# A change to a kernel

A Trainium2 kernel in raw Bass. Each change is traced through the code before it is run; then its result is given, and at the end why.

## The inputs

From the reference program:

~~~python
D_MODEL = 1024
BATCH = 1
SEQ = 512
DEPTH = 2
N_MEM = 256
EPS = 1e-6
HEAD_DIM = 128
RET_HEADS = D_MODEL // (2 * HEAD_DIM)
RET_DK = HEAD_DIM
RET_DV = HEAD_DIM
RET_CHUNK = 128
ROPE_BASE = 10000.0
HG_HEADS = D_MODEL // (2 * HEAD_DIM)
HG_DK = HEAD_DIM
HG_DV = HEAD_DIM
HG_CHUNK = 64
F_FLOOR = 1e-6
DSA_HEADS = D_MODEL // HEAD_DIM
DSA_HD = HEAD_DIM
DSA_BRANCHES = ((128, 1), (512, 4), (2048, 16))
DSA_BLOCK = 128
REL_BUCKETS = 32
REL_MAX_DIST = 2048
XA_HEADS = 4
XA_HD = D_MODEL // XA_HEADS
D_FF = ((8 * D_MODEL // 3 + 127) // 128) * 128
CONV_W = 3
N_EVEN = (DEPTH + 1) // 2
N_ODD = DEPTH // 2
EV_SIZES = (RET_HEADS * RET_DK, RET_HEADS * RET_DK, RET_HEADS * RET_DV, RET_HEADS * RET_DV,
            HG_HEADS * HG_DK, HG_HEADS * HG_DK, HG_HEADS * HG_DV, HG_HEADS * HG_DV)
EV_IN = sum(EV_SIZES)
EV_OUT = RET_HEADS * RET_DV + HG_HEADS * HG_DV
OD_IN = 3 * DSA_HEADS * DSA_HD
OD_OUT = DSA_HEADS * DSA_HD
CTX_LEN = 256
GRID_W = 64
A_GROUPS = 4
def setup_inputs(seed=0):
    out = dict(first_inputs(seed))
    for name, value in second_inputs(seed + 1).items():
        if name != "x":
            out[name + "_2"] = value
    return out
def setup_inputs(seed=0):
    import zlib
    import numpy as np
    out = dict(_drawn_inputs(seed))
    spreads = {}
    factors = {'ev_ret_norm_g': 4.965,
     'ev_hg_norm_g': 4.69,
     'od_q_norm_g': 8.0,
     'od_k_norm_g': 8.0,
     'xa_norm_g': 8.0,
     'xa_mem_norm_g': 8.0,
     'xa_q_norm_g': 8.0,
     'xa_k_norm_g': 8.0,
     'ffn_conv_b': 6.347,
     'norm_mix_w_2': 3.115,
     'norm_ffn_w_2': 3.083,
     'ab_sgu_norm_w_2': 8.0,
     'ab_sgu_b_2': 8.0,
     'ab_rel_bias_2': 8.0,
     'cd_decay_w_fwd_2': 4.219,
     'cd_decay_b_fwd_2': 22.373,
     'cd_decay_w_bwd_2': 3.999,
     'cd_decay_b_bwd_2': 22.876,
     'cd_head_norm_w_2': 8.0}
    for name, (base, spread) in spreads.items():
        noise = np.random.default_rng([zlib.crc32(name.encode()), seed]).standard_normal(out[name].shape)
        drawn = base * np.exp(spread * noise) if base else spread * noise
        out[name] = jnp.asarray(drawn.astype(out[name].dtype))
    for name, factor in factors.items():
        out[name] = (out[name] * factor).astype(out[name].dtype)
    return out
~~~

## The kernel

This version passes the check below. Parts that the changes do not touch are left out, as marked.

~~~python
from contextlib import ExitStack
import numpy as np
import concourse.bass as bass
from concourse import mybir
F32 = mybir.dt.float32
F32R = mybir.dt.float32r
I32 = mybir.dt.int32
ALU = mybir.AluOpType
ACT = mybir.ActivationFunctionType
AX = mybir.AxisListType
P = 128
D = 1024
KD = D // P
SEQ = 512
SIDE = 256
# ... lines 16 to 22 left out
KF = D_FF // P
# ... lines 24 to 109 left out
class Kernel:
# ... lines 111 to 152 left out
        self.slot_of, self.before_in_slot, self.last_in_slot, self.turn = [], [], {}, 0
# ... lines 154 to 160 left out
        self.chunk_used, self.bank_free, self.h_ready, self.loads, self.begun = {}, {}, {}, [], []
# ... lines 162 to 210 left out
        before = self.whole[-1] if self.whole else None
# ... lines 212 to 215 left out
        elif before in self.sevens:
# ... lines 217 to 234 left out
    def piece(self, c, i):
        at = (self.home_of[c] + i) % 8 * KQ * P
        return [x[:].rearrange("p a b -> p (a b)")[:, at:at + KQ * P].rearrange("p (k n) -> p k n", k=KQ)
                for x in (self.w_hi, self.w_lo)]
# ... lines 239 to 265 left out
    def stream(self, sp, end):
        while self.issued < min(end + RING, len(self.chunks)):
            i = self.issued
            before = self.before_in_slot[i]
            if self.slot_of[i] >= RING:
                if i >= end:
                    break
                if before is not None:
                    sp.wait_ge(*self.chunk_used[before])
            elif before is not None:
                sp.wait_ge(self.split_lo, self.lo_end[before])
            at = 0
            for src in self.chunks[i][2]:
                n = src.shape[-1]
                sp.dma_start(self.raw_chunk(i)[:, :, at:at + n], src).then_inc(self.landed[self.slot_of[i]], 16)
                at += n
            self.issued += 1
# ... lines 283 to 285 left out
    def hi_until(self, act, end):
        while self.next_hi < min(end, len(self.chunks)):
            c = self.next_hi
            self.next_hi += 1
            if self.nth[c] is None:
                continue
            assert c not in self.sevens
            self.wait_landed(act, c)
            self.wait_free(act, c)
            for half in self.halves(c):
                act.copy(self.split_chunk(c)[0][:, half], self.raw_chunk(c)[:, half]).then_inc(self.split_hi, 1)
    def lo_until(self, dve, end):
        while self.next_lo < min(end, len(self.chunks)):
            c = self.next_lo
            self.next_lo += 1
            if self.nth[c] is None:
                continue
            assert c not in self.sevens
            hi, lo = self.split_chunk(c)
            for x, half in enumerate(self.halves(c)):
                dve.wait_ge(self.split_hi, self.hi_end[c] - 1 + x)
                ins = dve.tensor_tensor(lo[:, half], self.raw_chunk(c)[:, half], hi[:, half].bitcast(F32), ALU.subtract)
            ins.then_inc(self.split_lo, 1)
# ... lines 309 to 316 left out
    def join(self, eng, *engines, entry=None):
        entry = self.entry if entry is None else entry
        for e in engines:
            for mark in entry.get(e, ()):
                eng.wait_ge(*mark)
        for mark, seen in self.loads:
            if eng not in seen:
                eng.wait_ge(*mark)
                seen.append(eng)
# ... lines 326 to 331 left out
def split_products(pe, out, w, x, first, last, more=False):
# ... lines 333 to 345 left out
    def up(self, by):
        self.total += by
        if self.engine != "dma":
            self.k.latest[self.lane][self.engine] = (self.handle, self.total)
        return self.handle, by
# ... lines 351 to 355 left out
        for e, mark in k.latest[x].items():
            k.entry.setdefault(e, []).append(mark)
    k.loads, k.begun = [x for x in k.loads if len(x[1]) < 4] + k.begun, []
# ... lines 359 to 379 left out
    def up(self, by):
        return self.shared.up(by)
# ... lines 382 to 429 left out
PLAIN = 2
def weight_plan(k):
    I, first = k.ins, {}
    def begin(name):
        first[name] = len(k.chunks)
# ... lines 435 to 470 left out
        gate, up = I["ffn_w_in"][l][:, 0:D_FF], I["ffn_w_in"][l][:, D_FF:2 * D_FF]
# ... lines 472 to 503 left out
    before = lambda g, who: sum(owner(x) == who for x in range(g))
# ... lines 505 to 538 left out
def norm_transpose(k, name, tiles, scale, shift, end):
# ... lines 540 to 553 left out
    s_sq, s_root, s_rstd, s_xn, s_xn_act, s_tr_x, s_tr_side, s_hi, s_full, s_full_act, s_lo = stage_sems(
# ... lines 555 to 560 left out
    full = lambda g: (s_full_act if by_act(g) else s_full)(count(g))
# ... lines 562 to 566 left out
    def _(act):
# ... lines 568 to 576 left out
        def fill(g):
# ... lines 578 to 585 left out
            ins.then_inc(*s_full_act.up(1))
        def high(g):
            kk, part = groups[g]
            dst = k.hi[:, kk, place_of(g)]
            if shift or g >= KD:
                act.wait_ge(*full(g))
                act.copy(dst, value(g)).then_inc(*s_hi.up(1))
# ... lines 593 to 628 left out
    def _(pe):
        seen = set()
        def turn(g, ts):
            kk, part = groups[g]
            for t in ts:
                if t not in seen:
                    seen.add(t)
                    for mark in normed.get(t, ()):
                        pe.wait_ge(*mark)
# ... lines 638 to 647 left out
        for g in range(KD, len(groups)):
            k.wait_bank(pe, 4 + (g - KD) // 2)
            turn(g, tiles[TX:]).then_inc(*s_tr_side.up(1))
        for g in range(nx):
            turn(g, late).then_inc(*s_tr_x.up(1))
        for g in range(nx, KD):
            pe.wait_ge(*s_lo(g - nx + 1))
            turn(g, early + late).then_inc(*s_tr_x.up(1))
# ... lines 656 to 666 left out
def begin_loads(k, sp, loads, s_loaded):
    if loads:
        k.join(sp, "pe", "dve", "act", "pool")
    for dst, src in loads:
        sp.dma_start(dst, src).then_inc(*s_loaded.up(16))
    if loads:
        k.loading(s_loaded(16 * len(loads)))
def token_spans(a, b):
    return [(max(a, lo), min(b, hi)) for lo, hi in ((0, SEQ), (SEQ, ALL)) if min(b, hi) > max(a, lo)]
def project_feature(k, name, first, cols, dst, tokens, act_fn=None, scale=None, loads=(), flow=True, lane=None,
# ... lines 677 to 684 left out
    before = lambda g, who: sum(owner(x) == who for x in range(g))
# ... lines 686 to 695 left out
    def _(sp):
        if loads:
            s_loaded, = stage_sems(k, name, "dma:loaded")
            begin_loads(k, sp, loads, s_loaded)
        k.stream(sp, first + n)
    def multiply(pe):
# ... lines 702 to 705 left out
        for mark in hold() if hold else ():
            pe.wait_ge(*mark)
# ... lines 708 to 784 left out
def project_rows(k, name, first, ncols, kt, tiles, evac, evac_on="both", y=None, loads=(), square=False, flow=True,
# ... lines 786 to 793 left out
    before = lambda g, who: sum(owner(x) == who for x in range(g))
# ... lines 795 to 803 left out
    s_loaded = stage_sems(k, name, "dma:loaded")[0] if loads else None
# ... lines 805 to 875 left out
    def low_parts(dve):
        link = None if lane else Chain(dve, s_chain)
        for i in range(n + 2):
            yield max(0, i - 1) * nt / nk
            if i == 2:
                if loads:
                    dve.wait_ge(*s_loaded(16 * len(loads)))
            if i >= 2:
                take_out("dve", dve, i - 2, link)
            if i < n and new_y(i):
# ... lines 886 to 888 left out
                dve.tensor_tensor(k.lo[:, r, 0:w_tok], y(q * KQ, size(q)), k.hi[:, r, 0:w_tok].bitcast(F32),
                                  ALU.subtract).then_inc(*s_y_lo.up(1))
# ... lines 891 to 896 left out
def project_token(k, name, first, ncols, dst, tiles, act_fn=None, loads=(), scaled=None, **where):
# ... lines 898 to 903 left out
def twin_norms(k, lane, heads, gates, sq, factors, gates_ready):
# ... lines 905 to 909 left out
    sums = k.ps[:, 0:4, :]
# ... lines 911 to 914 left out
    def _(pe):
# ... lines 916 to 920 left out
        def squares(which):
            for h in range(n):
                pe.wait_ge(*s_sq(n * which + h + 1))
                pe.matmul(sums[:, h], k.ones[:], sq[:, h % 2], start=True, stop=True).then_inc(*s_sums.up(1))
# ... lines 925 to 934 left out
    def _(act):
        k.join(act, "pe", "dve", "act", "pool")
        for which, x in enumerate(heads):
# ... lines 938 to 944 left out
            act.activation(factors[which], sums, ACT.Ln, scale=1.0 / P, bias=k.eps[:, 0:1]).then_inc(*s_rr.up(1))
# ... lines 946 to 948 left out
        def open_gates(which):
            for mark in gates_ready[which]:
                act.wait_ge(*mark)
# ... lines 952 to 956 left out
        act.copy(hi, hq).then_inc(*s_y_hi.up(1))
# ... lines 958 to 960 left out
    def _(dve):
# ... lines 962 to 981 left out
        dve.tensor_tensor(lo, hq, hi.bitcast(F32), ALU.subtract).then_inc(*s_y_lo.up(1))
# ... lines 983 to 989 left out
def split_part(k, name, src, slot):
# ... lines 991 to 993 left out
    def _(act):
        k.join(act, "pe", "dve", "act", "pool")
        act.copy(hi, src).then_inc(*s_y_hi.up(1))
    @k.block.vector
    def _(dve):
        dve.wait_ge(*s_y_hi(1))
        dve.tensor_tensor(lo, src, hi.bitcast(F32), ALU.subtract).then_inc(*s_y_lo.up(1))
# ... lines 1001 to 1013 left out
def out_project(k, name, first, y, kt, gate=None, loads=(), early=(), flow=False, tiles=tuple(range(TX)),
# ... lines 1015 to 1031 left out
    s_loaded = stage_sems(k, name, "dma:loaded")[0] if loads else None
# ... lines 1033 to 1089 left out
    def side_norms(act):
        for mark in others:
            act.wait_ge(*mark)
# ... lines 1093 to 1101 left out
    def _(act):
        k.join(act, "pe", "dve", "act", "pool")
        for q in range(nk):
            if y is not None and q >= len(early):
                if q >= 2:
                    act.wait_ge(*s_used(2 * (q - 1)))
                act.copy(k.hi[:, slots(q), span], y(q * KQ, size(q))[:, :, span]).then_inc(*s_y_hi.up(1))
            if sides and q == nk - 1:
                side_norms(act)
            if ahead and q == 1:
                act.copy(first_x[0], y(0, KQ)[:, :, 0:SEQ]).then_inc(*s_ahead_hi.up(1))
# ... lines 1113 to 1125 left out
        if not sides:
            for mark in others:
                act.wait_ge(*mark)
# ... lines 1129 to 1155 left out
    def _(dve):
        link = Chain(dve, s_chain)
        for q in range(nk):
            if y is not None and q >= len(early):
                dve.wait_ge(*s_y_hi(fresh(q)))
                dve.tensor_tensor(k.lo[:, slots(q), span], y(q * KQ, size(q))[:, :, span],
                                  k.hi[:, slots(q), span].bitcast(F32), ALU.subtract).then_inc(*s_y_lo.up(1))
            if ahead and q == 1:
                dve.wait_ge(*s_ahead_hi(1))
                dve.tensor_tensor(first_x[1], y(0, KQ)[:, :, 0:SEQ], first_x[0].bitcast(F32),
                                  ALU.subtract).then_inc(*s_ahead_lo.up(1))
# ... lines 1167 to 1170 left out
        if loads:
            dve.wait_ge(*s_loaded(16 * len(loads)))
# ... lines 1173 to 1201 left out
class Turn:
    def __init__(self, k, name, part, l, which, bank, value, xn):
        mark = "" if part == "x" else "_side"
# ... lines 1205 to 1209 left out
        self.s_tr, self.s_full, self.s_full_act, self.s_hi, self.s_lo = stage_sems(
# ... lines 1211 to 1224 left out
    def full(self, g):
        return self.s_full_act(g + 1) if self.part == "side" else (self.s_full_act if g % 2 else self.s_full)(g // 2 + 1)
    def scalar(self, act, gs):
        for g in gs:
            for x in (g, g + 1) if g % 2 == 0 else ():
                if self.by_act(x):
# ... lines 1231 to 1234 left out
                    act.activation(self.value(x), self.bank(x), ACT.Identity, scale=scale,
                                   bias=shift).then_inc(*self.s_full_act.up(1))
            act.wait_ge(*self.full(g))
            act.copy(self.k.hi[:, g, self.span], self.value(g)).then_inc(*self.s_hi.up(1))
    def vector(self, dve, gs):
        for g in gs:
# ... lines 1241 to 1247 left out
            dve.tensor_tensor(self.k.lo[:, g, self.span], self.value(g), self.k.hi[:, g, self.span].bitcast(F32),
                              ALU.subtract).then_inc(*self.s_lo.up(1))
    def ready(self):
        return {(g, self.part): self.s_lo(g + 1) for g in range(KD)}
class SideNorm:
# ... lines 1253 to 1257 left out
        self.turn = Turn(k, name, "side", l, which,
                         lambda g: k.ps[:, banks[g // 2 % 2], g % 2 * SIDE:(g % 2 + 1) * SIDE],
                         (lambda g: values[:, g, SEQ:ALL]) if values is not None else lambda g: rows[:, 4 + g % 4, 0:SIDE],
                         lambda t, g: rows[:, 4 * t + g // 2, SEQ + g % 2 * P:SEQ + (g % 2 + 1) * P])
# ... lines 1262 to 1270 left out
    def scalar(self, act, step):
# ... lines 1272 to 1286 left out
        else:
            self.turn.scalar(act, range(4 * step - 4, 4 * step))
    def vector(self, dve, step):
# ... lines 1290 to 1293 left out
        else:
            self.turn.vector(dve, range(4 * step - 4, 4 * step))
class Fetched:
# ... lines 1297 to 1303 left out
    def load_main(self, sp, q):
        r = self.of(q)
        if q > 1:
            sp.wait_ge(*self.s_main(16 * (q - 1)))
        sp.dma_start(self.main(q), self.rows[r, :, 0:SEQ].rearrange("m p n -> p m n")).then_inc(*self.s_main.up(16))
    def load_side(self, sp, q):
        r = self.of(q)
        if q:
            sp.wait_ge(*self.s_side(16 * q))
        sp.dma_start(self.side(q), self.rows[r, :, SEQ:ALL].rearrange("m p n -> p m n")).then_inc(*self.s_side.up(16))
# ... lines 1314 to 1319 left out
def out_both(k, name, first, side_first, y, kt, gate, loads, l, which, early=(), values=None, fetched=None):
# ... lines 1321 to 1330 left out
    s_sq, s_root, s_xn_act, s_sums, s_rstd, s_xn = stage_sems(
        k, name, "act:sq", "act:root", "act:xn_act", "dve:sums", "dve:rstd", "dve:xn")
    s_loaded, = stage_sems(k, name, "dma:loaded")
# ... lines 1334 to 1336 left out
    turn = Turn(k, name, "x", l, which, lambda g: k.ps[:, main_banks[TX + g % 4], :],
                (lambda g: values[:, g, 0:SEQ]) if values is not None else lambda g: rows[:, 8 + g % 4, 0:SEQ],
                lambda t, g: rows[:, 2 * t + g // 4, g % 4 * P:(g % 4 + 1) * P])
    halves, sums, rstd = k.stat[:, 16:24], k.stat[:, 0:TX], k.stat[:, 8:8 + TX]
# ... lines 1341 to 1347 left out
    main_rows = fetched.main if fetched else lambda q: y(q * KQ, size(q))[:, :, 0:SEQ]
    side_rows = fetched.side if fetched else lambda q: y(q * KQ, size(q))[:, :, SEQ:ALL]
    block = k.block
    for i in range(n):
        k.chunk_used[first + i] = s_used(i + 1) if i < n - 2 else used_main(i % 2, TX - 1)
        k.chunk_used[side_first + i] = s_side_used(i + 1) if i < n - 2 else used_side(i % 2, TS - 1)
    turned_at = {3: range(0, 4), 5 if nk == 2 else 8: range(4, 8)}
# ... lines 1355 to 1368 stand in the diff
            for q in range(nk - 2):
                k.stream(sp, side_first + 2 * q)
                sp.wait_ge(*s_side_lo(q + 1))
                fetched.load_side(sp, q + 2)
        k.stream(sp, side_first + n)
    @block.tensor
    def _(pe):
# ... lines 1376 to 1395 left out
        for q in range(nk):
            pe.wait_ge(*s_side_lo(q + 1))
            for c in range(2):
# ... lines 1399 to 1401 left out
                for s in range(TS):
# ... lines 1403 to 1410 left out
                    turn.tensor(pe, turned_at.get(2 * i + s, ()))
    @block.scalar
    def _(act):
# ... lines 1414 to 1421 left out
        def side_high(q):
            if q >= 2:
                act.wait_ge(*s_side_used(2 * (q - 1)))
            if fetched:
                act.wait_ge(*fetched.s_side(16 * (q + 1)))
            act.copy(k.hi[:, slots(q), SEQ:ALL], side_rows(q)).then_inc(*s_side_hi.up(1))
        for q in range(nk):
            if q >= len(early):
                if q >= 2:
                    act.wait_ge(*s_used(2 * (q - 1)))
                if fetched:
# ... lines 1433 to 1438 stand in the diff
        for t in range(TX):
            square(0, t)
        for t in range(TX - 1):
            square(1, t)
        k.hi_until(act, side_first + 3)
        square(1, TX - 1)
        act.wait_ge(*s_sums(1))
        act.activation(rstd, sums, ACT.Sqrt, scale=1.0 / D, bias=k.eps[:, 0:1]).then_inc(*s_root.up(1))
# ... lines 1447 to 1450 left out
        for i in range(n):
            if i % 2 == 0 and i // 2 + 1 < nk:
                side_high(i // 2 + 1)
            turn.scalar(act, taken(i))
            k.hi_until(act, side_first + i + 3)
    @block.vector
    def _(dve):
        link = Chain(dve, s_chain)
        def side_low(q):
            dve.wait_ge(*s_side_hi(q + 1))
            dve.tensor_tensor(k.lo[:, slots(q), SEQ:ALL], side_rows(q),
                              k.hi[:, slots(q), SEQ:ALL].bitcast(F32), ALU.subtract).then_inc(*s_side_lo.up(1))
# ... lines 1463 to 1469 left out
                evac("dve", dve, c, TX + s, k.ps[:, side_bank(c, s), :], link).then_inc(*s_side_added.up(1))
        for q in range(nk):
            if q >= len(early):
                dve.wait_ge(*s_y_hi(fresh(q)))
# ... lines 1474 to 1479 stand in the diff
        add(0, range(TX))
        k.lo_until(dve, side_first + 1)
        add(1, range(TX - 1))
        k.lo_until(dve, side_first + 2)
        add(1, (TX - 1,))
        dve.wait_ge(*s_sq(2 * TX))
        dve.tensor_tensor(sums, halves[:, 0:TX], halves[:, TX:2 * TX], ALU.add).then_inc(*s_sums.up(1))
        k.lo_until(dve, side_first + 3)
# ... lines 1488 to 1492 left out
        for i in range(n):
            if i % 2 == 0 and i // 2 + 1 < nk:
                side_low(i // 2 + 1)
            turn.vector(dve, taken(i))
            if i == n - 2:
                add_sides(0)
            k.lo_until(dve, side_first + i + 3)
# ... lines 1500 to 1503 left out
    for g in range(4):
        k.bank_free[main_banks[TX + g]] = turn.s_lo(5 + g)
    k.h_ready = turn.ready()
    side = SideNorm(k, name, l, which, s_side_added, rows, (6, 7), values)
    k.h_ready.update(side.turn.ready())
    k.squared, k.normed = set(), {}
    return side
class Scales:
    def __init__(self, k, name, after, banks):
        self.k, self.after, self.banks, self.seen = k, after, banks, []
# ... lines 1514 to 1518 left out
    def tensor(self, pe, g):
# ... lines 1520 to 1530 left out
        for i, b in enumerate(self.banks):
# ... lines 1532 to 1551 left out
class Memory:
    def __init__(self, k, name, side, gain, squares, total, scale, after, banks):
        self.k, self.side, self.gain, self.squares, self.total, self.scale = k, side, gain, squares, total, scale
        self.after, self.banks, self.seen = after, banks, []
# ... lines 1556 to 1598 left out
    def vector(self, dve, i):
        k = self.k
        if i == 2:
            k.join(dve, "pe", "dve", "act", "pool", entry=self.entry)
            for kk in range(KD):
                dve.wait_ge(*self.s_hi(kk + 1))
                dve.scalar_tensor_tensor(self.tile(kk, 1), k.MT[:, kk], self.gain(kk), self.tile(kk, 0).bitcast(F32),
                                         ALU.mult, ALU.subtract).then_inc(*self.s_lo.up(1))
# ... lines 1607 to 1616 left out
class Columns:
# ... lines 1618 to 1624 left out
    def high(self, act, m):
# ... lines 1626 to 1631 left out
    def low(self, dve, m):
# ... lines 1633 to 1635 left out
        dve.scalar_tensor_tensor(lo, k.XT[:, m], self.gain(m), hi.bitcast(F32), ALU.mult,
                                 ALU.subtract).then_inc(*self.s_lo.up(1))
# ... lines 1638 to 1647 left out
def out_columns(k, name, first, quarters, home, gain, loads=(), flow=True):
# ... lines 1649 to 1653 left out
    s_loaded = stage_sems(k, name, "dma:loaded")[0] if loads else None
# ... lines 1655 to 1668 left out
    def _(pe):
# ... lines 1670 to 1672 left out
        for q in range(nk):
            seen = []
            for c in range(2):
                k.wait_split(pe, first + 2 * q + c)
                w = k.split_chunk(first + 2 * q + c)
                for m in range(KQ * c, KQ * c + KQ):
                    if q == 0:
                        k.wait_bank(pe, m)
                    for j, (pair, mark) in enumerate(tiles(q)):
                        if mark[1] not in seen:
                            seen.append(mark[1])
                            pe.wait_ge(*mark)
# ... lines 1685 to 1691 left out
    def _(act):
        k.join(act, "pe", "dve", "act", "pool")
        for q in range(nk):
            if q in fresh:
# ... lines 1696 to 1698 left out
                act.copy(k.slots[:, at[0]:at[0] + len(at), 0, :], src).then_inc(*s_y_hi.up(1))
# ... lines 1700 to 1707 left out
    def _(dve):
        k.join(dve, "pe", "dve", "act", "pool")
        for q in range(nk):
            if q in fresh:
# ... lines 1712 to 1714 left out
                dve.tensor_tensor(lo, src, hi.bitcast(F32), ALU.subtract).then_inc(*s_y_lo.up(1))
# ... lines 1716 to 1727 left out
def head_norm(k, name, heads, w, dim, gain, scale_log=None, center=False, gate=None, sq=None, rr=None, ready=None,
# ... lines 1729 to 1764 left out
    def _(act):
# ... lines 1766 to 1771 left out
        for n4 in range(nh // 4):
            for h in range(4 * n4, 4 * n4 + 4):
                if center:
                    act.wait_ge(*s_centered(h + 1))
                for mark in ready(h) if ready else ():
                    act.wait_ge(*mark)
# ... lines 1778 to 1795 left out
        if gate and not gated:
            k.share("act", 1)
            for mark in gate_ready or ():
                act.wait_ge(*mark)
# ... lines 1800 to 1950 left out
def attention_across(k, name, units, nk, scores, table, v_of, chunks, bufs, first, ready, values, homes):
# ... lines 1952 to 1971 left out
    def _(pe):
# ... lines 1973 to 1982 left out
        def mix(u):
            h, it = units[u]
            pe.wait_ge(*s_pt(u + 1))
            for mark in values if u == 0 else ():
                pe.wait_ge(*mark)
# ... lines 1988 to 2015 left out
    def _(dve):
# ... lines 2017 to 2034 left out
        def low(h):
            for c in range(chunks):
                m = chunks * h + c
                dve.wait_ge(*s_hi(m + 1))
                dve.tensor_tensor(k.slots[:, homes[m], 1, :], k.ps[:, obank(h, c), :],
                                  k.slots[:, homes[m], 0, :].bitcast(F32), ALU.subtract).then_inc(*s_lo.up(1))
# ... lines 2041 to 2050 left out
    def _(act):
        def copy_pt(u):
# ... lines 2053 to 2055 left out
            act.copy(PT[:, u % 2, 0:nb(u), :].rearrange("p a b -> p (a b)"), tbank(u)).then_inc(*s_pt.up(1))
        def high(h):
            act.wait_ge(*s_pv(TX * h + TX))
            for c in range(chunks):
                act.copy(k.slots[:, homes[chunks * h + c], 0, :], k.ps[:, obank(h, c), :]).then_inc(*s_hi.up(1))
# ... lines 2061 to 2085 left out
def attention_pairs(k, name, units, wide, scores, table, v_of, out_of, bufs, end=0):
# ... lines 2087 to 2198 left out
    def _(act):
        def copy_pt(u, g):
# ... lines 2201 to 2203 left out
            act.copy(PT[:, u % 2, 4 * g:4 * g + 4].rearrange("p a b -> p (a b)"), tbank(u, g)).then_inc(*s_pt.up(1))
# ... lines 2205 to 2214 left out
        def sums(p):
# ... lines 2216 to 2218 left out
            act.copy(recips[:, p % 2, 0:per * P], k.ps[:, 7, 0:per * P]).then_inc(*s_recips.up(1))
        for u in range(n + 4):
            if u >= 4 and (u - 3) % per == 0:
                sums((u - 3) // per - 1)
            if wide and u < n:
# ... lines 2224 to 2226 left out
                act.copy(both(L[:, u % 2], ALL)[:, :, SEQ:ALL], xbanks(u)).then_inc(*s_side.up(1))
# ... lines 2228 to 2233 left out
def turn(k, name, O, nf, tiles, dst, end=0):
# ... lines 2235 to 2254 left out
def setup(k):
    I = k.ins
    s_cols, s_loaded, s_filled, *s_x = stage_sems(k, "setup", "dma:cols", "dma:loaded", "dve:filled",
# ... lines 2258 to 2262 left out
    def _(sp):
# ... lines 2264 to 2268 left out
        sp.dma_start(k.perms[:], I["ident"]).then_inc(*s_loaded.up(16))
# ... lines 2270 to 2396 left out
def hgrn_core(k, q, key, lf, v, y, consts, bufs):
# ... lines 2398 to 2403 left out
    s_exp, s_turned_out, s_out, s_scored, s_turned, s_kv, s_mixed, s_cleared = stage_sems(
# ... lines 2405 to 2520 left out
    def _(dve):
# ... lines 2522 to 2550 left out
        def mark(h):
# ... lines 2552 to 2627 left out
def early_loads(k, name, loads):
    s_loaded, = stage_sems(k, name, "dma:loaded")
# ... lines 2630 to 2685 left out
def memory_attention(k, W, l):
# ... lines 2687 to 2725 left out
    mixed = attention_across(k, f"xa{l}", units, lambda it: SIDE, scores, None,
# ... lines 2727 to 2740 left out
def conv_ffn(k, W, l):
# ... lines 2742 to 2772 left out
    def _(pe):
        def mod_blocks(four):
            for x in range(4):
                k.wait_landed(pe, block_chunk(4 * four + x))
            for mark in k.conditions_ready if four == 0 else ():
                pe.wait_ge(*mark)
# ... lines 2779 to 2828 left out
    def _(act):
        k.hi_until(act, chunk(0) + 1)
        done = 0
        for m in range(KF + 1):
            while done < 12 and MOD_AT[done] < 2 * m:
# ... lines 2834 to 2836 left out
                act.copy(rows[:, done % 2], bank(done)).then_inc(*s_rows.up(1))
# ... lines 2838 to 2846 left out
            if 10 <= m < 10 + KQ:
                act.wait_ge(*s_product(m - 9))
                act.copy(part[0][:, m - 10], act_t[:, m - 10]).then_inc(*s_y_hi.up(1))
# ... lines 2850 to 2854 left out
    def _(dve):
# ... lines 2856 to 2865 left out
        for m in range(KF + 1):
# ... lines 2867 to 2895 left out
            if 10 <= m < 10 + KQ:
                x = m - 10
                dve.wait_ge(*s_y_hi(x + 1))
                dve.tensor_tensor(part[1][:, x], act_t[:, x], part[0][:, x].bitcast(F32), ALU.subtract).then_inc(*s_y_lo.up(1))
# ... lines 2900 to 2918 left out
def odd_mixer(k, W):
# ... lines 2920 to 2956 left out
    mixed = attention_across(k, "od", units, lambda it: (it + 1) * P,
# ... lines 2958 to 2971 left out
    loads = [(g[:, i].rearrange("p (k n) -> p k n", k=KD),
              bass.AP(r.tensor, r.offset + (4 * l + 2 * which) * D + i * P, [[0, P], [2 * P, KD], [1, P]])) for i in range(2)]
# ... lines 2974 to 3051 left out
def ab_mixer(k, W):
# ... lines 3053 to 3067 left out
    low, high = (0, 1), (2, 3, 4, 5, 6, 7)
# ... lines 3069 to 3092 left out
    gate, loads = gate_tables(k, A, 0, 0)
    return out_both(k, "abo", W["mix_out0"], W["mix_out0_side"], lambda kk, n: y[:, kk:kk + n, :], KD, gate, loads, 0, 1,
                    values=k.full_rows())
def fourier(k, y, part, tab, chan, gg, ft, lane, banks):
# ... lines 3097 to 3124 left out
    def take_out(act):
        for x, (over, i) in enumerate(steps):
# ... lines 3127 to 3130 left out
            act.copy(gg[:, i % 4] if over == "time" else y[:, i], bank(x)).then_inc(*s_out.up(1))
        yield n
        act.wait_ge(*s_out(n))
        act.copy(part[0], y).then_inc(*s_out.up(1))
    def low_parts(dve):
        yield n
        dve.wait_ge(*s_out(n + 1))
        dve.tensor_tensor(part[1], y, part[0].bitcast(F32), ALU.subtract).then_inc(*s_lo.up(1))
# ... lines 3139 to 3143 left out
def gla_decay(k, al, a_low, decw, tmp, span):
# ... lines 3145 to 3157 left out
    def _(dve):
# ... lines 3159 to 3163 left out
        for m in range(4):
            dve.wait_ge(*s_log(m + 5))
            dve.scalar_tensor_tensor(al[:, m], al[:, m], 0.0, tmp[:, m], ALU.min, ALU.subtract).then_inc(*s_sum.up(1))
# ... lines 3167 to 3198 left out
def gla_core(k, qk, cum, v, consts, bufs, entry, end):
    now, later = consts
    grown, kd, kdT, qe, ke, states, first = bufs
# ... lines 3202 to 3208 left out
    s_exp, s_turned_out, s_out, s_turned, s_kv, s_scored, s_mixed = stage_sems(
# ... lines 3210 to 3220 left out
    def _(pe):
        k.join(pe, "pe", "dve", "act", "pool", entry=entry)
        fill("pe", "first")
        for pair in range(2):
# ... lines 3225 to 3274 left out
            ins.then_inc(*s_mixed.up(1))
# ... lines 3276 to 3278 left out
    def _(act):
# ... lines 3280 to 3286 left out
        def turn_out(pair, back):
# ... lines 3288 to 3291 left out
            act.copy(kdT[:, back, 0:4].rearrange("p a b -> p (a b)"), k.ps[:, 0, :]).then_inc(*s_turned_out.up(1))
            act.wait_ge(*s_turned(2 * x + 2))
            act.copy(kdT[:, back, 4:6].rearrange("p a b -> p (a b)"), k.ps[:, 1, 0:SIDE]).then_inc(*s_turned_out.up(1))
        def take_out(pair):
            act.wait_ge(*s_mixed(pair + 1))
            for h in range(2):
                act.copy(cum[:, 2 * pair + h, 0:SEQ], k.ps[:, h, :]).then_inc(*s_out.up(1))
# ... lines 3299 to 3318 left out
    def _(dve):
# ... lines 3320 to 3335 left out
        def run(pair, back):
# ... lines 3337 to 3340 left out
            if pair:
                dve.wait_ge(*s_mixed(1))
# ... lines 3343 to 3354 left out
        def mask(pair, h):
            if pair:
                dve.wait_ge(*s_mixed(1))
# ... lines 3358 to 3371 left out
        k.lo_until(dve, end + 2)
# ... lines 3373 to 3375 left out
def cd_mixer(k, W, norm):
# ... lines 3377 to 3383 left out
    project_feature(k, "cdq", W["cd_q"], 256, lambda m, a, b: qk[:, m, a:b], (0, SEQ), scale=lambda m: 0.125,
                    banks=(0, 1), late=(norm, {1: 0}, {2: (0,)}),
# ... lines 3386 to 3388 left out
    project_feature(k, "cdk", W["cd_k"], 256, lambda m, a, b: qk[:, 2 + m, a:b], (0, ALL), banks=(3, 4, 5, 2),
                    late=(norm, {0: 1}, {1: (1, 2)}))
    project_feature(k, "cda", W["cd_a"], 32, lambda m, a, b: a_low[0:32, a:b], (0, ALL))
    lane = Lane(k)
    high = (4, 5, 6, 7)
    project_feature(k, "cdg", W["cd_g"], 512, lambda m, a, b: g[:, m, a:b], (0, SEQ), act_fn=ACT.Silu, lane=lane, banks=high)
    project_token(k, "cdf", W["cd_f"], 1, lambda i, t: ft[:, t, :], list(range(TX)), lane=lane, banks=high)
    project_token(k, "cdv", W["cd_v"], 1, lambda i, t: v[:, t, :], list(range(TALL)), lane=lane, banks=(2, 3) + high)
# ... lines 3397 to 3409 left out
    gg, first = H(4, SEQ), H(2, P)
# ... lines 3411 to 3421 left out
    gate, loads = gate_tables(k, A, 1, 0)
    out_project(k, "cdo", W["mix_out1"], lambda kk, n: al[:, kk - KQ:kk - KQ + n, 0:SEQ], KD, gate, loads, early=[part],
                flow=True)
def swiglu_seven(k, W, norm):
    w = TALL // 2 * P
    first = W["glu_in0"]
    plain = [(m, part) for part in (0, 1) for m in range(PLAIN)]
    nth = {x: i + 1 for i, x in enumerate(plain)}
    n = KF - PLAIN
    s_mm_done, s_silu, s_product, s_y_hi, s_y_lo = stage_sems(
        k, "glu0", "pe:mm_done", "act:silu", "dve:product", "act:y_hi", "dve:y_lo")
    s_combined, s_mixed_hi, s_mixed_lo, s_stored = stage_sems(
        k, "glu0", "dve:pair", "act:ahead_hi", "dve:ahead_lo", "dma:stored")
# ... lines 3435 to 3441 stand in the diff
    up_of = lambda m, part: k.ps[:, 3 * m + 1, :] if part == 0 else k.ps[:, 3 * m + 2, SIDE:2 * SIDE]
    A = Arena(k)
    at = A.at
    mixed = [A(KQ, w) for _ in range(8)]
    mixed_r = [k.arena_r[:, at + i * KQ * w:at + (i + 1) * KQ * w].rearrange("p (k n) -> p k n", k=KQ) for i in range(8)]
    t1, t2, t3, t4 = (A(KQ, P) for _ in range(4))
    sil = t4.rearrange("p k n -> p (k n)")
    full = k.full_rows()
# ... lines 3450 to 3455 left out
    even = lambda x, r: blocks(x)[:, r, :, 0, :]
    odd = lambda x, r: blocks(x)[:, r, :, 1, :]
    threes = lambda x: x.rearrange("p k (b n) -> p k b n", n=P)
    row = lambda x: x.rearrange("p (b n) -> p b n", n=P)
    act_half = lambda x: act_t.rearrange("p (b two n) -> p b two n", two=2, n=P)[:, :, x, :]
    low, high = slice(0, KQ), slice(KQ, KD)
    bank = lambda m, x: k.ps[:, 3 * (m % 2) + x, 0:w]
# ... lines 3463 to 3475 stand in the diff
        c = first + m
        if m < PLAIN:
            k.chunk_used[c] = s_mm_done(nth[m, 1])
        else:
            for i in range(7):
                k.piece_used[c, i] = done(m, i)
    @block.sync
    def _(sp):
        k.stream(sp, first + PLAIN)
        for m, part in plain:
# ... lines 3486 to 3492 stand in the diff
                sp.wait_ge(*stored(m))
                sp.dma_start(early_rows, k.act_rows[0:KQ, :, 0:SEQ].rearrange("m p n -> p m n")).then_inc(*s_stored.up(16))
        sp.wait_ge(*stored(KF - 1))
    @block.tensor
    def _(pe):
        for m, part in plain:
# ... lines 3499 to 3502 left out
            for half, out in enumerate((gate_of(m, part), up_of(m, part))):
# ... lines 3504 to 3509 left out
                if part == 0 and (m, half) in ((0, 1), (1, 0)):
                    norm.tensor(pe, m)
        for m in range(PLAIN, KF):
            c, j = first + m, m - PLAIN
            free = ([s_left(j - 1), s_gate_odd(j - 1), s_up_even(j - 1)] if j >= 2 else
                    [s_product(nth[m - PLAIN, 1])] * 3) + [s_two(j + 1), s_one(j + 1), s_three(j + 1), s_up_odd(j + 1)]
            for i in range(7):
                k.wait_piece(pe, c, i)
                if j == 0 and needs[i]:
                    pe.wait_ge(*s_mixed_lo(needs[i]))
                pe.wait_ge(*free[i])
                v = k.piece(c, i)
# ... lines 3522 to 3526 left out
    def _(act):
        def piece(c, i):
            if i == 0:
                k.wait_landed(act, c)
# ... lines 3531 to 3536 stand in the diff
                k.hi_until(act, first + PLAIN)
                norm.scalar(act, 0)
            act.wait_ge(*s_mm_done(nth[m, part]))
            if nth[m, part] > 1:
                act.wait_ge(*s_product(nth[m, part] - 1))
            at = span(part)
            act.activation(sil[:, 0:at.stop - at.start], gate_of(m, part), ACT.Silu).then_inc(*s_silu.up(1))
# ... lines 3544 to 3557 stand in the diff
            if not last:
                piece(c, 0)
            act.wait_ge(*done(m, 0))
            if j:
                act.wait_ge(*s_gate_odd(j))
            act.copy(one, bank(m, 0)).then_inc(*s_taken.up(1))
            if last:
                act.wait_ge(*stored(KQ + 3))
                act.copy(k.hi[:, low, 0:SEQ], early_rows).then_inc(*s_y_hi.up(1))
                k.hi_until(act, c + 1)
            else:
                for i in range(1, 5):
                    piece(c, i)
# ... lines 3571 to 3574 left out
            if not last:
                for i in range(5, 7):
                    piece(c, i)
# ... lines 3578 to 3580 left out
    def _(dve):
        def combine(c):
            k.wait_landed(dve, c)
            if c - 1 in k.sevens:
                k.wait_piece(dve, c - 1, 3)
            dve.tensor_tensor(t1, raw(c, 0, 1), raw(c, 0, 0), ALU.subtract).then_inc(*s_combined.up(1))
            dve.tensor_tensor(t3, raw(c, 1, 1), raw(c, 0, 1), ALU.subtract).then_inc(*s_combined.up(1))
            dve.wait_ge(*combined(c, 1))
            dve.tensor_tensor(t2, raw(c, 1, 1), t1, ALU.subtract).then_inc(*s_combined.up(1))
        def combine_last(c):
            dve.wait_ge(*combined(c, 3))
# ... lines 3592 to 3595 left out
            dve.tensor_tensor(t4, raw(c, 1, 0), t2, ALU.subtract).then_inc(*s_combined.up(1))
        def piece(c, i):
            k.piece_lo(dve, c, i, standing(c)[i])
        def close(m):
            j = m - PLAIN
            dve.wait_ge(*done(m, 6))
            dve.wait_ge(*s_product(len(plain) + j))
            dve.tensor_tensor(up_even, two, bank(m, 2), ALU.add).then_inc(*s_halves.up(1))
            dve.wait_ge(*s_left(j + 1))
            if j:
                dve.wait_ge(*stored(m - 1))
            dve.wait_ge(*s_up_even(j + 1))
# ... lines 3608 to 3613 stand in the diff
                k.lo_until(dve, first + PLAIN)
                norm.vector(dve, 0)
            dve.wait_ge(*s_silu(nth[m, part]))
            if m:
                dve.wait_ge(*s_stored(16 * (nth[m, part] - 1)))
            at = span(part)
            dve.tensor_tensor(plain_t[part], sil[:, 0:at.stop - at.start], up_of(m, part), ALU.mult).then_inc(*s_product.up(1))
# ... lines 3621 to 3647 stand in the diff
            if j:
                close(m - 1)
            if not last:
                combine(c)
                combine_last(c)
                piece(c, 0)
                piece(c, 1)
# ... lines 3655 to 3657 left out
            if last:
                dve.wait_ge(*s_y_hi(1))
                dve.tensor_tensor(k.lo[:, low, 0:SEQ], early_rows, k.hi[:, low, 0:SEQ].bitcast(F32),
                                  ALU.subtract).then_inc(*s_y_lo.up(1))
            else:
                piece(c, 2)
                piece(c, 3)
            dve.wait_ge(*done(m, 3))
            dve.tensor_tensor(three, one, bank(m, 1), ALU.add).then_inc(*s_halves.up(1))
            if last:
                k.lo_until(dve, c + 1)
# ... lines 3669 to 3671 left out
            if not last:
                piece(c, 4)
                piece(c, 5)
# ... lines 3675 to 3678 left out
            if not last:
                piece(c, 6)
        close(KF - 1)
    k.bank_free, k.h_ready = {}, {}
    for m in (KF - 2, KF - 1):
        for x, free in enumerate((s_left, s_gate_odd, s_up_even)):
            k.bank_free[3 * (m % 2) + x] = free(m - PLAIN + 1)
    A.at = 12 * ALL
    mains, sides = A(2 * KQ * SEQ), A(2 * KQ * SIDE)
    gate, loads = gate_tables(k, A, 0, 1)
    assert A.at <= ARENA - KQ * SEQ
    return out_both(k, "gluo0", W["glu_out0"], W["glu_out0_side"], None, KF, gate, loads, 1, 0, early=[s_y_lo(1)],
                    fetched=Fetched(k, "gluo0", KF, mains, sides))
def swiglu(k, W, l, norm=None):
# ... lines 3693 to 3699 left out
    first = W[f"glu_in{l}"]
# ... lines 3701 to 3704 left out
    nth = {x: i + 1 for i, x in enumerate(order)}
# ... lines 3706 to 3739 left out
    def _(act):
        k.hi_until(act, first + 1)
        for m, part in order:
# ... lines 3743 to 3753 left out
            if not side and 8 <= m < 8 + KQ:
                act.wait_ge(*s_product(m - 7))
                act.copy(ahead[0][:, m - 8], act_t[:, m - 8]).then_inc(*s_y_hi.up(1))
            if side and (m, part) == (KF - 1, 0):
                act.wait_ge(*s_product(nth[KQ - 1, 0]))
                act.copy(early[0], act_t[:, 0:KQ, 0:SEQ]).then_inc(*s_y_hi.up(1))
    @block.vector
    def _(dve):
        k.lo_until(dve, first + 1)
        for m, part in order:
# ... lines 3764 to 3772 left out
            if not side and 8 <= m < 8 + KQ:
                dve.wait_ge(*s_y_hi(m - 7))
                dve.tensor_tensor(ahead[1][:, m - 8], act_t[:, m - 8], ahead[0][:, m - 8].bitcast(F32),
                                  ALU.subtract).then_inc(*s_y_lo.up(1))
            if side and (m, part) == (KF - 1, 0):
                dve.wait_ge(*s_y_hi(1))
                dve.tensor_tensor(early[1], act_t[:, 0:KQ, 0:SEQ], early[0].bitcast(F32), ALU.subtract).then_inc(*s_y_lo.up(1))
# ... lines 3780 to 3786 left out
    gate, loads = gate_tables(k, A, l, 1)
# ... lines 3788 to 3792 left out
def final_norm(k):
# ... lines 3794 to 3796 left out
    s_loaded, s_root, s_rstd, s_done = stage_sems(k, "final", "dma:loaded", "act:root", "dve:rstd", "dve:done")
# ... lines 3798 to 3800 left out
    def _(sp):
        k.join(sp, "pe", "dve", "act", "pool")
        sp.dma_start(w, bass.AP(fw.tensor, fw.offset, [[0, P], [1, D]])).then_inc(*s_loaded.up(16))
# ... lines 3804 to 3812 left out
    def _(dve):
# ... lines 3814 to 3816 left out
        dve.wait_ge(*s_loaded(16))
# ... lines 3818 to 3820 left out
def build(nc, ins, out):
    with ExitStack() as ctx:
# ... lines 3823 to 3832 left out
        norm = ab_mixer(k, W)
        norm = swiglu_seven(k, W, norm)
# ... lines 3835 to 3883 left out
~~~

## The check

Each version is built for the chip and then run in the instruction-level simulator with its race detector on. The run must end, and the outputs must be finite and agree with the reference within bounds. A version can fail by a data race, a semaphore race, a deadlock, NaN or inf, wrong values, a read of memory that it has not written, or a refusal by the build. The simulator fills memory that was never written with NaN and refuses most reads of bytes that still belong to an earlier tile.

## Change 1, to the kernel above

~~~diff
--- before.py
+++ after.py
@@ -1355,14 +1355,19 @@
     taken = lambda i: [g for g in range(KD) if i == (2 + g // 4 if nk == 2 else 2 + g // 2)]
     @block.sync
     def _(sp):
-        begin_loads(k, sp, loads, s_loaded)
-        if fetched:
+        if not fetched:
+            begin_loads(k, sp, loads, s_loaded)
+        else:
+            k.join(sp, "pe", "dve", "act", "pool")
             fetched.load_main(sp, 1)
             fetched.load_side(sp, 0)
-            fetched.load_main(sp, 2)
-            fetched.load_side(sp, 1)
             for q in range(nk):
                 k.stream(sp, first + 2 * q + 2)
+                if q == 0:
+                    fetched.load_main(sp, 2)
+                    fetched.load_side(sp, 1)
+                if q == 1:
+                    begin_loads(k, sp, loads, s_loaded)
                 if q >= 1 and q + 2 < nk:
                     sp.wait_ge(*s_y_lo(fresh(q)))
                     fetched.load_main(sp, q + 2)
@@ -1433,6 +1438,8 @@
                     act.wait_ge(*fetched.s_main(16 * q))
                 act.copy(k.hi[:, slots(q), 0:SEQ], main_rows(q)).then_inc(*s_y_hi.up(1))
             if q == 1:
+                if fetched:
+                    k.hi_until(act, first + 3)
                 side_high(0)
             k.hi_until(act, first + 2 * q + 2)
         k.hi_until(act, side_first + 1)
@@ -1474,6 +1481,8 @@
                 dve.tensor_tensor(k.lo[:, slots(q), 0:SEQ], main_rows(q),
                                   k.hi[:, slots(q), 0:SEQ].bitcast(F32), ALU.subtract).then_inc(*s_y_lo.up(1))
             if q == 1:
+                if fetched:
+                    k.lo_until(dve, first + 3)
                 side_low(0)
             k.lo_until(dve, first + 2 * q + 2)
         dve.wait_ge(*s_loaded(16 * len(loads)))
@@ -3435,7 +3444,8 @@
     s_seven, s_taken, s_halves = stage_sems(k, "glu0", "pe:used", "act:out", "dve:sums")
     s_one, s_left, s_right = (lambda j, x=x: s_taken(3 * j - 3 + x) for x in (1, 2, 3))
     s_two, s_three, s_up_odd, s_gate_odd, s_up_even = (lambda j, x=x: s_halves(5 * j - 5 + x) for x in (1, 2, 3, 4, 5))
-    s_mixed = lambda i: s_combined(i)
+    s_mixed = lambda i: s_combined((1, 2, 7, 3)[i])
+    mixed_nth = (2, 1, 3, 4)
     block = k.block
     span = lambda part: slice(0, SEQ) if part == 0 else slice(SEQ, ALL)
     gate_of = lambda m, part: k.ps[:, 3 * m, :] if part == 0 else k.ps[:, 3 * m + 2, 0:SIDE]
@@ -3463,13 +3473,13 @@
     pair = lambda of, r: [of(x, r) for x in (k.hi, k.lo)]
     mix = lambda i: [threes(mixed_r[2 * i]), threes(mixed_r[2 * i + 1])]
     moving = [pair(even, low), mix(1), mix(0), mix(2), pair(even, high), pair(odd, high), mix(3)]
-    needs = [0, 2, 1, 3, 0, 0, 4]
+    needs = [0, 1, 2, 3, 0, 0, 4]
     into = [0, 1, 2, 1, 0, 1, 2]
     opens = (0, 1, 2)
     done = lambda m, i: s_seven(7 * (m - PLAIN) + i + 1)
     raw = lambda c, a, b: k.raw_chunk(c)[:, (low, high)[a], b * P:(b + 1) * P]
     standing = lambda c: [raw(c, 0, 0), t2, t1, t3, raw(c, 1, 0), t4, raw(c, 1, 1)]
-    combined = lambda c, i: s_combined(4 * (c - first - PLAIN) + 4 + i)
+    combined = lambda c, i: s_combined((0, 4, 5, 6, 8)[i] if c == first + PLAIN else 4 * (c - first - PLAIN) + 4 + i)
     made = [0, 3, 1, 2, 0, 4, 0]
     stored = lambda m: s_stored(16 * (len(plain) + m - PLAIN + (1 if m <= KQ + 2 else 2)))
     for m in range(KF):
@@ -3486,7 +3496,7 @@
             sp.wait_ge(*s_product(nth[m, part]))
             sp.dma_start(k.act_rows[m, :, span(part)], plain_t[part]).then_inc(*s_stored.up(16))
         for m in range(PLAIN, KF):
-            k.stream(sp, min(first + m + 2, first + KF))
+            k.stream(sp, first + (KF + 1 if m == KF - 1 else min(m + 2, KF)))
             sp.wait_ge(*s_product(len(plain) + m - PLAIN + 1))
             sp.dma_start(k.act_rows[m], act_t).then_inc(*s_stored.up(16))
             if m == KQ + 2:
@@ -3531,6 +3541,9 @@
             if made[i]:
                 act.wait_ge(*combined(c, made[i]))
             k.piece_hi(act, c, i, standing(c)[i])
+        def mix_high(i):
+            act.wait_ge(*s_mixed(i))
+            act.copy(mixed_r[2 * i], mixed[2 * i + 1]).then_inc(*s_mixed_hi.up(1))
         k.hi_until(act, first + 1)
         for m, part in plain:
             if (m, part) == (0, 0):
@@ -3544,14 +3557,18 @@
             if (m, part) == (0, 0):
                 norm.scalar(act, 1)
                 norm.scalar(act, 2)
-                for i in range(4):
-                    act.wait_ge(*s_mixed(i + 1))
-                    act.copy(mixed_r[2 * i], mixed[2 * i + 1]).then_inc(*s_mixed_hi.up(1))
+                mix_high(1)
+                mix_high(0)
             if (m, part) == (0, 1):
-                for i in range(4):
-                    piece(first + PLAIN, i)
-        for i in range(4, 7):
-            piece(first + PLAIN, i)
+                piece(first + PLAIN, 0)
+                piece(first + PLAIN, 1)
+                mix_high(2)
+                piece(first + PLAIN, 2)
+                piece(first + PLAIN, 3)
+        piece(first + PLAIN, 4)
+        piece(first + PLAIN, 5)
+        mix_high(3)
+        piece(first + PLAIN, 6)
         for m in range(PLAIN, KF):
             c, j = first + m + 1, m - PLAIN
             last = m == KF - 1
@@ -3608,6 +3625,18 @@
             dve.tensor_tensor(act_half(0), row(gate_even), row(up_even), ALU.mult)
             dve.wait_ge(*s_right(j + 1))
             dve.tensor_tensor(act_half(1), row(gate_odd), row(up_odd), ALU.mult).then_inc(*s_product.up(1))
+        sums = [threes(mixed[2 * i + 1]) for i in range(4)]
+        terms = ((odd(full, low), odd(full, high), ALU.add), (sums[0], even(full, low), ALU.subtract),
+                 (even(full, low), odd(full, low), ALU.subtract), (even(full, high), sums[1], ALU.subtract))
+        def mix_sum(i):
+            a, b, op = terms[i]
+            if i % 2:
+                dve.wait_ge(*s_mixed(i // 2))
+            dve.tensor_tensor(sums[i], a, b, op).then_inc(*s_combined.up(1))
+        def mix_low(i):
+            dve.wait_ge(*s_mixed_hi(mixed_nth[i]))
+            dve.tensor_tensor(mixed_r[2 * i + 1], mixed[2 * i + 1], mixed_r[2 * i].bitcast(F32),
+                              ALU.subtract).then_inc(*s_mixed_lo.up(1))
         k.lo_until(dve, first + 1)
         for m, part in plain:
             if (m, part) == (0, 0):
@@ -3621,27 +3650,24 @@
             if (m, part) == (0, 0):
                 norm.vector(dve, 1)
                 norm.vector(dve, 2)
-                for mark in [norm.turn.s_full_act(KD)]:
-                    dve.wait_ge(*mark)
-                sums = [threes(mixed[2 * i + 1]) for i in range(4)]
-                for i, (a, b, op) in enumerate(((odd(full, low), odd(full, high), ALU.add),
-                                                (sums[0], even(full, low), ALU.subtract),
-                                                (even(full, low), odd(full, low), ALU.subtract),
-                                                (even(full, high), sums[1], ALU.subtract))):
-                    if i % 2:
-                        dve.wait_ge(*s_mixed(i // 2 + 1))
-                    dve.tensor_tensor(sums[i], a, b, op).then_inc(*s_combined.up(1))
-                for i in range(4):
-                    dve.wait_ge(*s_mixed_hi(i + 1))
-                    dve.tensor_tensor(mixed_r[2 * i + 1], mixed[2 * i + 1], mixed_r[2 * i].bitcast(F32),
-                                      ALU.subtract).then_inc(*s_mixed_lo.up(1))
+                dve.wait_ge(*norm.turn.s_full_act(KD))
+                for i in (0, 1, 3):
+                    mix_sum(i)
+                mix_low(1)
+                combine(first + PLAIN)
             if (m, part) == (0, 1):
-                combine(first + PLAIN)
-                for i in range(4):
-                    piece(first + PLAIN, i)
+                piece(first + PLAIN, 0)
+                piece(first + PLAIN, 1)
+                mix_low(0)
+                piece(first + PLAIN, 2)
+                mix_sum(2)
+                mix_low(2)
+                piece(first + PLAIN, 3)
         combine_last(first + PLAIN)
-        for i in range(4, 7):
-            piece(first + PLAIN, i)
+        piece(first + PLAIN, 4)
+        piece(first + PLAIN, 5)
+        mix_low(3)
+        piece(first + PLAIN, 6)
         for m in range(PLAIN, KF):
             c, j = first + m + 1, m - PLAIN
             last = m == KF - 1
~~~

### Trace

1. Hunks in diff order.
   - `out_both` sync: `begin_loads` moves to q == 1 when `fetched`; `load_main(2)` and `load_side(1)` move behind the first `k.stream`. Touches s_main, s_side, s_loaded.
   - `out_both` scalar and vector: `hi_until` / `lo_until(first + 3)` before `side_high(0)` / `side_low(0)`. Touches split_hi, split_lo.
   - `s_mixed` becomes counts (1, 2, 7, 3) of s_combined; `mixed_nth = (2, 1, 3, 4)` is new.
   - `needs` becomes [0, 1, 2, 3, 0, 0, 4]; `combined` gets (0, 4, 5, 6, 8) for the first seven chunk.
   - `swiglu_seven` sync: the last `stream` end becomes first + KF + 1.
   - `swiglu_seven` scalar: new `mix_high`; two of the four high copies now stand among `piece` calls.
   - `swiglu_seven` vector: new `mix_sum` and `mix_low`; sums, lows and `combine` are spread over the plain products.

2. `out_both` sync. D_FF is 2816, so KF = 22, and with KQ = 4 nk is 6; q == 1 therefore exists. `load_main(1)` raises s_main to 16 and `load_side(0)` raises s_side to 16. At q = 0 the stream runs, then `load_main(2)` waits `s_main(16)` and `load_side(1)` waits `s_side(16)`; both are met by DMAs already issued. At q = 1 main(3) follows `s_y_lo(fresh(1))` and waits `s_main(32)`. Could the delayed loads starve the first stream? It waits at most for low parts of chunks below first + 2, and q = 0 on scalar and vector (`len(early)` is 1) only runs `hi_until(first + 2)` and `lo_until(first + 2)`, with no fetch wait. Closed by those lines.

3. `begin_loads` at q = 1 joins again and sends the gate tables. The vector reader waits `s_loaded(16 * len(loads))` only after its whole q loop. Sync reaches q = 1 after a stream that needs splits up to about first + 3. Those need `side_high(0)`, fed by `load_side(0)` before the loop. No wait on the tables stands in that path, so the move closes.

4. The new `hi_until(first + 3)` precedes `side_high(0)`, and `lo_until(first + 3)` precedes `side_low(0)`, the same order on both engines. Splitting chunk first + 2 may wait for PE to use chunk first, through `s_used(1)`, which belongs to the main products. The printed side products wait `s_side_lo` in their own later loop. No cycle.

5. Last stream in `swiglu_seven`. At m = 21 the end is first + 23 instead of first + 22, so one more ring chunk may be issued, whose predecessor in a plain ring is first + 22. Its low part is made by `k.lo_until(dve, c + 1)` with c = first + 22, after `s_y_hi(1)` and `done(21, 3)`. `s_y_hi(1)` needs `stored(KQ + 3)`, an earlier sync iteration. `close(20)` needs `stored(19)`, also earlier. None needs sync's store at m = 21. The slot table is left out; on the printed lines this closes.

6. s_combined counts on vector. The order of `plain` is (0,0), (1,0), (0,1), (1,1). In (0,0): `mix_sum(0)` gives 1, `mix_sum(1)` waits 1 and gives 2, `mix_sum(3)` waits `s_mixed(1)` = 2 and gives 3. `combine` gives t1 = 4, t3 = 5, waits `combined(c, 1)` = 4, and gives t2 = 6. In (0,1) `mix_sum(2)` gives 7. `combine_last` waits 6 and gives t4 = 8. The tuple (0, 4, 5, 6, 8) matches, and the next chunk starts at 4 * 1 + 4 + 1 = 9. The values agree.

7. High and low orders. Scalar makes 1, 0, 2, 3, so s_mixed_hi counts are 2, 1, 3, 4 for indices 0 to 3, as `mixed_nth` says. Vector makes lows 1, 0, 2, 3. `moving` uses mix(1) at piece 1 (need 1), mix(0) at piece 2 (need 2), mix(2) at piece 3 (need 3) and mix(3) at piece 6 (need 4). `needs` matches.

8. Early `combine`: t1, t2 and t3 are separate from `sil`, which is t4. The combination in t4 is written only in `combine_last`, after all plain products. The third chunk's landing needs at most the splits of first and first + 1, done at the latest by `lo_until(dve, first + PLAIN)` at the start of (0,0). Closed.

9. Does the interleaving in (0,0) advance? Scalar: `mix_high(1)` waits 2, then `mix_high(0)` waits 1. Vector reaches 3 before `mix_low(1)` waits s_mixed_hi(1). This is met.

10. Interleaving in (0,1). Scalar, in issue order:
   - `piece(first + PLAIN, 0)`, `piece(first + PLAIN, 1)`
   - `mix_high(2)`: `act.wait_ge(*s_mixed(2))`, which is s_combined ≥ 7
   - `piece(first + PLAIN, 2)`, `piece(first + PLAIN, 3)`

   Vector, in issue order:
   - `piece(…, 0)`, `piece(…, 1)`, `mix_low(0)`
   - `piece(first + PLAIN, 2)`
   - `mix_sum(2)`, which gives s_combined 7
   - `mix_low(2)`, `piece(…, 3)`

   Scalar's piece 0 needs nothing from `made`; piece 1 needs `combined(c, 3)` = 6, already there. Vector's lows 0 and 1 follow, and `mix_low(0)` needs s_mixed_hi(2), already there. Vector then stands at the low part of piece 2, and s_combined is 6.

11. Can vector pass that low part? `k.piece_lo(dve, c, 2, standing(c)[2])` makes the low part of t1, the source minus the high part that scalar writes in `k.piece_hi(act, c, 2, …)`. The body of `piece_lo` is left out. The printed twin `lo_until` does `dve.wait_ge(self.split_hi, …)` before its subtract, and the subtraction is meaningless without the high copy. Scalar issues that copy only after `mix_high(2)`, which wants s_combined = 7. The seventh increment comes only from `mix_sum(2)`, behind vector's piece 2.

12. Could another increment make 7? The remaining ones are from `combine_last` and later combines, all on vector behind the same point. The Trainium skill's PSUM page says the ScalarE and VectorE queues are strict FIFO, so neither engine can step over its blocked instruction. Scalar waits for 7 and vector waits for piece 2's high part: a closed cycle, independent of timing.

13. The later group: scalar does 4, 5, `mix_high(3)` (wants 3, long met), 6; vector does 4, 5, `mix_low(3)` (wants high 4), 6. That order would run. Piece 4's high part has no `made` entry and piece 5 wants 8 from `combine_last`, issued before vector's piece 4. Only the middle group is crossed.

14. Weighing: counts, needs and the out stage hold. The cycle between `mix_high(2)` and the low part of piece 2 is met in the first swiglu stage on every schedule. The one unseen link is the wait inside `piece_lo`; if it were missing, a race would stand there instead. The forecast is a deadlock.

Verdict before the run: it deadlocks (chance of passing: 4 in 100).

### Result

The version deadlocked.

~~~text
DeadlockException: Deadlock detected!
simulate(): machine quiescent with 10 timeline(s) still parked — deadlock:
  Core 0: DVE waits for ACT, ACT waits for DVE.
  Core 0: DVE is stuck at I-21505 (TensorTensor, kernel.py:248): weights_split_hi (Sem106) is 314 and must be >= 315. ACT I-20917 (TensorCopy, kernel.py:241) would add 1, but comes 2 instructions after I-20914, where ACT is stuck; 279 more instructions would add to it.
  Core 0: ACT is stuck at I-20914 (TensorCopy, kernel.py:3546): dve_pair (Sem180) is 14 and must be >= 15. DVE I-21506 (TensorTensor, kernel.py:3635) would add 1, but comes 1 instruction after I-21505, where DVE is stuck; 77 more instructions would add to it.
  Core 0: PE is stuck at I-18914 (EventSemaphore, just before kernel.py:333): weights_split_lo (Sem107) is 158 and must be >= 159. DVE I-21505 (TensorTensor, kernel.py:248) would add 1, but DVE is stuck at it; 208 more instructions would add to it.
  Core 0: PL is stuck at I-28087 (EventSemaphore, just after kernel.py:2424): barrier_Pool_Activation_PE_DVE_SP_gather (Sem96) is 0 and must be >= 4. ACT I-28078 (Drain, just after kernel.py:3837) woul
~~~

## Trying a fix

Steps 10 to 12 found it: ACT's I-20914 is `mix_high(2)`'s copy, wanting 15 in `dve_pair` over 14. I-21505, the low part of piece 2, holds `mix_sum(2)` at I-21506 behind 315. Scalar must make piece 2's high part first.

~~~diff
--- before.py
+++ after.py
@@ -3563,6 +3563,6 @@
                 piece(first + PLAIN, 0)
                 piece(first + PLAIN, 1)
+                piece(first + PLAIN, 2)
                 mix_high(2)
-                piece(first + PLAIN, 2)
                 piece(first + PLAIN, 3)
         piece(first + PLAIN, 4)
~~~

Scalar now makes piece 2's high part, which needs `combined(c, 1)`, already given. Vector then passes its low part and runs `mix_sum(2)`, so `mix_high(2)` and `mix_low(2)` follow. The order within `split_hi` and within `s_mixed_hi` is unchanged, and no count or buffer moves. Piece 3 follows on both engines. What remains is a fault hidden behind this stage, in the longer last stream or the moved loads of `out_both`, whose slot tables are left out. Chance of passing: 85 in 100.

The patched version passed the check.

The run confirms that the reordered scalar lines let both engines advance, and that no second fault stood behind them in the simulator; the patched version was not run on a chip. The patch cures the fault. It gives up no part of the change: `mix_high(2)` could not start before vector had passed piece 2 anyway. Moving `mix_sum(2)` ahead of vector's `piece(first + PLAIN, 2)` would be another place to mend. That the high part needs nothing else still unmet rests partly on the left-out body of `piece_hi`.

## Why change 1 failed

The deciding rule is that ACT and DVE each take their instructions in order. The Trainium skill's PSUM page calls the ScalarE and VectorE queues strict FIFO, so a chip would hang too (not run). Before the change, both engines finished all four sums, high copies and low parts in the `(0, 0)` turn, ahead of any `piece` call, so no mixing step could stand across a piece's split.

The trace in hindsight. The verdict before the run was right, and steps 10 to 12 decided it. Recounted: `s_mixed` (1, 2, 7, 3), the last `combined` count 8, the next chunk's first count 9, and nk 6 all hold. Step 11 rested on the left-out body of `piece_lo`; the message settles that the wait on weights_split_hi is there. Steps 2 to 5 and 8 leaned on unprinted slot tables and waits; the patched version keeps those lines, so the simulator finds no fault in them, which says nothing of a chip.

To carry over. When work on two engines is interleaved anew, write both issue lists side by side and check that each wait's producer does not stand behind an instruction that needs, directly or through another engine, something issued after that wait. Correct counts alone do not show this.
